# A change to a kernel

A Trainium2 kernel in Tile for eight cores. Each change is traced through the code before it is run; then its result is given, and at the end why.

## The inputs

From the reference program:

~~~python
D_MODEL = 1024
BATCH = 1
SEQ = 512
DEPTH = 2
N_MIXERS = 2
N_A = (DEPTH + 1) // 2
N_B = DEPTH // 2
HG_EXPAND = 128
HG_HEADS = D_MODEL // 128
HG_FDIM = HG_HEADS * HG_EXPAND
HG_VDIM = D_MODEL // HG_HEADS
HG_CHUNK = 64
FOX_HEAD_DIM = 64
FOX_HEADS = D_MODEL // FOX_HEAD_DIM
FOX_BLOCK = 128
D_FF = 4 * D_MODEL
N_MOD = 6
EPS = 1e-6
kernel_name = "hybrid_hgrn2_fox_adaln_block"
_drawn_inputs = setup_float32
def setup_float32(seed: int = 0) -> dict:
    key = jax.random.key(0)
    ks = jax.random.split(key, 20)
    D, F = D_MODEL, HG_FDIM
    nrm = jax.random.normal
    return {
        "x": nrm(ks[0], (BATCH, SEQ, D), jnp.float32),
        "c": nrm(ks[1], (BATCH, D), jnp.float32),
        "w_mod": nrm(ks[2], (DEPTH, D, N_MOD * D), jnp.float32) * (0.5 * D ** -0.5),
        "b_mod": nrm(ks[3], (DEPTH, N_MOD * D), jnp.float32) * 0.02,
        "norm1_w": 1.0 + 0.05 * nrm(ks[4], (DEPTH, D), jnp.float32),
        "norm2_w": 1.0 + 0.05 * nrm(ks[5], (DEPTH, D), jnp.float32),
        "hg_w_in": nrm(ks[6], (N_A, D, 2 * F + 2 * D), jnp.float32) * D ** -0.5,
        "hg_w_out": nrm(ks[7], (N_A, D, D), jnp.float32) * D ** -0.5,
        "hg_lb": 0.5 * nrm(ks[8], (DEPTH + 1, F), jnp.float32),
        "hg_gn_w": 1.0 + 0.05 * nrm(ks[9], (N_A, HG_VDIM), jnp.float32),
        "fox_w_in": nrm(ks[10], (N_B, D, 4 * D + FOX_HEADS), jnp.float32) * D ** -0.5,
        "fox_b_f": jax.random.uniform(ks[11], (N_B, FOX_HEADS), jnp.float32, 1.0, 4.0),
        "fox_qn_w": 1.0 + 0.05 * nrm(ks[12], (N_B, FOX_HEAD_DIM), jnp.float32),
        "fox_kn_w": 1.0 + 0.05 * nrm(ks[13], (N_B, FOX_HEAD_DIM), jnp.float32),
        "fox_w_out": nrm(ks[14], (N_B, D, D), jnp.float32) * D ** -0.5,
        "mlp_w1": nrm(ks[15], (DEPTH, D, D_FF), jnp.float32) * D ** -0.5,
        "mlp_w2": nrm(ks[16], (DEPTH, D_FF, D), jnp.float32) * D_FF ** -0.5,
        "final_w": 1.0 + 0.05 * nrm(ks[17], (D,), jnp.float32),
    }
def setup_float32(seed=0):
    import zlib
    import numpy as np
    out = dict(_drawn_inputs(seed))
    spreads = {}
    factors = {'norm1_w': 3.949,
     'hg_lb': 8.0,
     'hg_gn_w': 4.854,
     'fox_qn_w': 21.494,
     'fox_kn_w': 8.0,
     'norm2_w': 4.5}
    for name, (base, spread) in spreads.items():
        noise = np.random.default_rng([zlib.crc32(name.encode()), seed]).standard_normal(out[name].shape)
        drawn = base * np.exp(spread * noise) if base else spread * noise
        out[name] = __import__('jax').numpy.asarray(drawn.astype(out[name].dtype))
    for name, factor in factors.items():
        out[name] = (out[name] * factor).astype(out[name].dtype)
    return out
def setup_inputs():
    return {k: jnp.asarray(v).astype(jnp.bfloat16) for k, v in setup_float32(0).items()}
~~~

## The kernel

This version passes the check below. Parts that the changes do not touch are left out, as marked.

~~~python
import numpy as np
import concourse.bass as bass
from concourse import mybir
AF = mybir.ActivationFunctionType
ALU = mybir.AluOpType
AX = mybir.AxisListType
BF = mybir.dt.bfloat16
F32 = mybir.dt.float32
G = [list(range(8))]
R8 = ("core_a", "core_b", "hbm")
EPS = 1e-6
D, S = 1024, 512
NH = 2
N = S // NH
NB = N // 128
def input_shard_spec():
    return {
        "x": (None, None, R8),
        "c": (None, R8),
        "w_mod": (None, R8, None),
        "hg_w_out": (None, None, R8),
        "hg_lb": (None, R8),
        "fox_b_f": (None, R8),
        "fox_w_out": (None, None, R8),
        "mlp_w1": (None, None, R8),
        "mlp_w2": (None, R8, None),
    }
# ... lines 28 to 45 left out
def kernel(tc, ins, outs):
    nc = tc.nc
    from contextlib import ExitStack
    es = ExitStack()
    with es:
        cp = es.enter_context(tc.tile_pool(name="cp", bufs=1))
        wk = es.enter_context(tc.tile_pool(name="wk", bufs=2))
        pp = es.enter_context(tc.tile_pool(name="pp", bufs=1, space=bass.MemoryType.PSUM))
        ET = mybir.EngineType
        with tc.manual_schedule(engines={ET.PE, ET.Activation, ET.DVE, ET.Pool, ET.SP}):
            _body(tc, nc, ins, outs, cp, wk, pp)
def _body(tc, nc, ins, outs, cp, wk, pp):
    import ml_dtypes
    C = _consts()
    V, SC, PE, PL = nc.vector, nc.scalar, nc.tensor, nc.gpsimd
    ctr = [0]
    def nm(p):
        ctr[0] += 1
        return f"{p}_{ctr[0]}"
    def sb(shape, dt=F32, name="t"):
        return cp.tile(shape, dt, name=nm(name))
    def wt(shape, dt=F32, tag="t", bufs=2):
        return wk.tile(shape, dt, name=nm(tag), tag=tag, bufs=bufs)
    def ps(tag="mm", bufs=4, shape=(128, 512), dt=F32):
        return pp.tile(list(shape), dt, name=nm(tag), tag=tag, bufs=bufs)
    def psb():
        return ps("mm", 2)
    def psf():
        return ps("fl", 1)
    def psa():
        return ps("at", 2)
    def pss():
        return ps("sm", 1)
    def pso():
        return ps("o", 2)
    def warm(n, alloc=psf):
        p = alloc()
        for _ in range(n):
            PE.matmul(p[:], lhsT=onesb[:, 0:128], rhs=onesb[:], start=True, stop=True)
# ... lines 85 to 89 left out
    def ld(out, in_):
        nc.sync.dma_start(out=out, in_=in_)
    def gate(ap):
        V.memset(ap, 0.0)
# ... lines 94 to 107 left out
    def load_hw(i):
        sec = (1, 0, 3, 2)[i]
        ld(hw[:, :, i * 128:(i + 1) * 128], hwd[:, :, bass.ds(pid_sp * 128 + sec * 1024, 128)])
# ... lines 111 to 126 left out
    AT = sb([128, 4, 128], BF, "AT")
# ... lines 128 to 149 left out
    def open_exchanges(which, tiles, views=()):
# ... lines 151 to 162 left out
    def send(key, src, a2a=False):
        cc, dst, sem = coll["cc"], coll["dst"][key], coll["sem"][key]
        if a2a:
            inc = cc.remote_dma_broadcast_einops(dst, src, remote_sem=sem, rearrange="R p S f -> S p R f")
        else:
            inc = cc.remote_dma_broadcast_einops(dst, src, remote_sem=sem, repeat="R p f -> S p R f")
        cc.wait_inc(sem, inc, acquire=[dst])
        return dst
    def big(tag):
        return wt([128, 8, N], BF, tag, 4)
    def small():
        return wt([128, 8, NB], F32, "sse", 12)
    def quarter(key, q):
        return lambda tiles: tiles[key][:].rearrange("p r f -> p (r f)").rearrange("p (q r f) -> p q r f", q=2, r=8)[:, q]
# ... lines 177 to 191 left out
    def mod_mm(l, a, b, p=None):
        o_ = a
        if p is None:
            p = pss()
            pmod_tile[0] = p
        else:
            o_ = 0
        for m in range(a, b):
            PE.matmul(p[:, m - o_:m - o_ + 1], lhsT=wmod[l][:, m * 128:(m + 1) * 128], rhs=cact[:], start=True, stop=True)
        return p[:, 0:b - o_]
    def mod_out(p):
        mine = sb([128, p.shape[1]], F32, "mmine")
        V.tensor_copy(mine[:], p)
        return mine[:]
    def mod_recv(l, a, b, every):
        msum = sb([128, b - a], F32, "msum")
        V.tensor_reduce(msum[:], every.rearrange("p r f -> p f r"), axis=AX.X, op=ALU.add)
        V.tensor_add(mod[l][:, a:b], msum[:], bmod[l][:, a:b])
    mev = send("mod0a", mod_out(mod_mm(0, 0, 16)))
    for t in (mbrow0, mbrow1, fbrow):
        PL.memset(t[:], 0.0)
# ... lines 213 to 272 left out
    def own(dst, src, k):
        tmp = sb([128, k, 8], F32, "owntmp")
        V.tensor_mul(tmp[:], src.rearrange("p (m k) -> p m k", k=8), oneh[:].unsqueeze(1).to_broadcast([128, k, 8]))
        V.tensor_reduce(dst, tmp[:], axis=AX.X, op=ALU.add)
    def split_cols(rc, nb):
        hl = wt([128, 2, nb], BF, f"hl{nb}")
        V.tensor_copy(hl[:, 0, :], rc)
        V.tensor_sub(hl[:, 1, :], rc, hl[:, 0, :])
        return hl
    def bcast_cols(p2, hl, nb):
        for b in range(nb):
            for i in range(2):
                PE.matmul(p2[:, b * 128:(b + 1) * 128], lhsT=hl[:, i, b:b + 1].to_broadcast([128, 128]), rhs=identb, start=(i == 0), stop=(i == 1))
    def stats_0(sse, nb=NB):
        ss = wt([128, nb], F32, f"ss{nb}")
        V.tensor_reduce(ss[:], sse.rearrange("p r b -> p b r"), axis=AX.X, op=ALU.add)
        var = wt([128, nb], F32, f"var{nb}")
        V.tensor_scalar(var[:], ss[:], 1.0 / D, EPS, op0=ALU.mult, op1=ALU.add)
        r = wt([128, nb], F32, f"rs{nb}")
        PL.tensor_tensor(r[:], var[:], pwr[:, 0:nb], op=ALU.pow)
        return var, r, nb
    def stats_1(a):
        var, r, nb = a
        sd = wt([128, nb], BF, f"sd{nb}")
        V.tensor_mul(sd[:], var[:], r[:])
        return r, sd, split_cols(r[:], nb)
    def stats_a(sse, nb=NB):
        return stats_1(stats_0(sse, nb))
    def stats_act(sse, nb=NB, split=True):
        ss = wt([128, nb], F32, f"ss{nb}")
        V.tensor_reduce(ss[:], sse.rearrange("p r b -> p b r"), axis=AX.X, op=ALU.add)
        lv = wt([128, nb], F32, f"var{nb}")
        SC.activation(lv[:], ss[:], AF.Ln, bias=epscol[:], scale=1.0 / D)
        r = wt([128, nb], F32, f"rs{nb}")
        SC.activation(r[:], lv[:], AF.Exp, scale=-0.5)
        sd = wt([128, nb], BF, f"sd{nb}")
        SC.activation(sd[:], lv[:], AF.Exp, scale=0.5)
        return r, sd, split_cols(r[:], nb) if split else None
    def stats_b(a, nb=NB, alloc=pss, act=True, rb=True):
# ... lines 312 to 319 left out
        if act:
            V.tensor_copy(std_row[:], p[:, 0:nb * 128])
        r_bc = wt([128, nb * 128], F32, f"r_bc{nb}", 1 if nb == 4 else 2)
        if act and rb:
            SC.activation(r_bc[:], p2[:, 0:nb * 128], AF.Copy)
        return dict(r=r[:], std_row=std_row, r_bc=r_bc, p=p, p2=p2)
    st0 = stats_0(xsse, 4)
    mod_recv(0, 0, 16, mev)
# ... lines 328 to 330 left out
    shb = {}
    def make_sh(l, i):
        t = sb([128, 8], BF, "shb")
        V.tensor_copy(t[:], mod[l][:, 24 * i:24 * i + 8])
        shb[l, i] = t
    for k in range(8):
# ... lines 337 to 340 left out
        if k == 1:
            make_sh(0, 0)
    st0 = stats_1(st0)
    def bias_cols(sh, w, chunks, ncol, rows=True, alloc=pss, defer=False):
# ... lines 345 to 348 left out
                PE.matmul(p[0:mw, m:m + 1], lhsT=w[:, k, m * 128:m * 128 + mw], rhs=sh[:, k:k + 1], start=(k == 0), stop=(k == 7))
        if not rows:
            bf = sb([128, 4], F32, "bcolf")
            if alloc is not pss or defer:
                return bf, p
            V.tensor_copy(bf[:], p[:, 0:4])
            return bf
        bc = sb([128, 5], BF, "bcol")
        lo, hi = chunks[0], min(chunks[-1] + 1, 4)
        V.tensor_copy(bc[:, lo:hi], p[:, lo:hi])
        if chunks[-1] == 4:
            V.tensor_copy(bc[0:ncol - 512, 4:5], p[0:ncol - 512, 4:5])
        return bc
    def bias_rows(bc, r, chunks, ncol, act=False):
        p = pss()
        for m in chunks:
            if m < 4:
                PE.matmul(p[:, m * 128:(m + 1) * 128], lhsT=bc[:, m:m + 1].to_broadcast([128, 128]), rhs=identb, start=True, stop=True)
        lo, hi = chunks[0] * 128, min(chunks[-1] + 1, 4) * 128
        if act:
            SC.activation(r[0:1, lo:hi], p[0:1, lo:hi], AF.Copy)
        else:
            V.tensor_copy(r[0:1, lo:hi], p[0:1, lo:hi])
        if chunks[-1] == 4:
            mw = ncol - 512
            p = psf()
            PE.matmul(p[0:1, 0:mw], lhsT=bc[0:mw, 4:5], rhs=identb[0:mw, 0:mw], start=True, stop=True)
            SC.activation(r[0:1, 512:ncol], p[0:1, 0:mw], AF.Copy)
    def mm8(p, w, c0, cn, xa):
        for k in range(8):
            PE.matmul(p, lhsT=w[:, k, c0:c0 + cn], rhs=xa[:, k, :], start=(k == 0), stop=False)
    def r1(p, c0, cn, brow, std_row):
        PE.matmul(p, lhsT=brow[:, c0:c0 + cn], rhs=std_row[:], start=False, stop=True)
    def mm8_tok(p, w, c0, cn, xa, b):
        for k in range(8):
            PE.matmul(p, lhsT=xa[:, k, b * 128:(b + 1) * 128], rhs=w[:, k, c0:c0 + cn], start=(k == 0), stop=False)
    def r1_tok(p, c0, cn, brow, std_row, b):
        PE.matmul(p, lhsT=std_row[:, b * 128:(b + 1) * 128], rhs=brow[:, c0:c0 + cn], start=False, stop=True)
    xa = xT
    pf = psb()
    def pfk(*ks):
        for k in ks:
            PE.matmul(pf[:], lhsT=hw[:, k, 0:128], rhs=xa[:, k, :], start=(k == 0), stop=False)
    pfk(0, 1)
    bc0 = bias_cols(shb[0, 0], hw, [0, 1], 512)
    pfk(2, 3, 4, 5, 6, 7)
    st = stats_b(st0, 4)
    r_bc, std_row, r = st["r_bc"], st["std_row"], st["r"]
    bias_rows(bc0, hbrow, [0, 1], 512)
    pq = psb()
    def pqk(*ks):
        for k in ks:
            PE.matmul(pq[:], lhsT=hw[:, k, 128:256], rhs=xa[:, k, :], start=(k == 0), stop=False)
    pqk(0, 1, 2, 3)
    r1(pf[:], 0, 128, hbrow, std_row)
    zf = sb([128, S], F32, "zf4")
    for h in range(NH):
        sl = slice(h * N, (h + 1) * N)
        V.tensor_mul(zf[:, sl], pf[:, sl], r_bc[:, sl])
        SC.activation(zf[:, sl], zf[:, sl], AF.Tanh, scale=0.5)
    bc1 = bias_cols(shb[0, 0], hw, [2, 3], 512)
    pqk(4, 5, 6, 7)
    bias_rows(bc1, hbrow, [2, 3], 512)
    r1(pq[:], 128, 128, hbrow, std_row)
    T = sb([128, S], F32, "T4")
    V.tensor_scalar(T[:], zf[:], fb[:], fa[:], op0=ALU.mult, op1=ALU.add)
    KLs = [wt([128, S], BF, "KL4", 8)]
    SC.activation(KLs[0][:], zf[:], AF.Identity, bias=ka[:], scale=kb[:])
    tots = [T]
    for lev in range(1, 8):
        nt = wt([128, S >> lev], F32, f"tot{lev}", 1)
        t3 = tots[-1][:].rearrange("p (n two) -> p n two", two=2)
        PL.tensor_mul(nt[:], t3[:, :, 0], t3[:, :, 1])
        tots.append(nt)
    def tview(t, b_):
        return t[:].rearrange("p (n two b) -> p n two b", two=2, b=b_)
    def grow(src, lev, side, tag, bufs):
        b_ = 1 << (lev - 1)
        n2 = S // (2 * b_)
        t3 = tots[lev - 1][:].rearrange("p (n two) -> p n two", two=2)
        dst = wt([128, S], BF, tag, bufs)
        V.tensor_mul(tview(dst, b_)[:, :, side, :], tview(src, b_)[:, :, side, :], t3[:, :, 1 - side:2 - side].to_broadcast([128, n2, b_]))
        SC.activation(tview(dst, b_)[:, :, 1 - side, :], tview(src, b_)[:, :, 1 - side, :], AF.Copy)
        return dst
    def klev():
        lev = len(KLs)
        if lev < 8:
            KLs.append(grow(KLs[-1], lev, 0, "KL4", 8))
    klev()
    zq = wt([128, S], BF, "zq4", 1)
    V.tensor_mul(zq[:], pq[:], r_bc[:])
    tq = wt([128, S], BF, "tq4", 1)
    SC.activation(tq[:], zq[:], AF.Tanh, scale=0.5)
    klev()
    klev()
    v = sb([128, 4, 128], BF, "v4")
    pvs = []
    for i in range(2):
        pv = psa()
        for b in range(2 * i, 2 * i + 2):
            mm8_tok(pv[:, (b % 2) * 128:(b % 2 + 1) * 128], hw, 384, 128, xa, b)
            r1_tok(pv[:, (b % 2) * 128:(b % 2 + 1) * 128], 384, 128, hbrow, std_row, b)
        pvs.append(pv)
    QR = wt([128, S], BF, "QR4", 3)
    V.scalar_tensor_tensor(QR[:], tq[:], 1.0, zq[:], op0=ALU.add, op1=ALU.mult)
    q2 = wt([128, S], BF, "QR4", 3)
    V.tensor_mul(q2[:], QR[:], T[:])
    pa = [psb() for _ in range(2)]
    pmod = mod_mm(0, 16, 48)
    pcol = pmod_tile[0][:, 64:75]
    PE.matmul(pcol, lhsT=rows2[:], rhs=identb[0:11, 0:11], start=True, stop=True)
    def diag(lev, q, k):
        for g in range(16):
            blk, i = g // 4, g % 4
            o_ = (blk % 2) * 192 + lev * 32
            PE.matmul(pa[blk // 2][32 * i:32 * i + 32, o_:o_ + 32], lhsT=k[:, g * 32:(g + 1) * 32], rhs=q[:, g * 32:(g + 1) * 32], start=True, stop=True, tile_position=(0, 32 * i))
    diag(0, QR, KLs[0])
    QR = q2
    p67 = pso()
    pg = psf()
    def pgk(k):
        PE.matmul(pg[:], lhsT=hw[:, k, 256:384], rhs=xa[:, k, :], start=(k == 0), stop=False)
    for lev in range(1, 8):
        nQ = grow(QR, lev, 1, "QR4", 3)
        klev()
        KL = KLs[lev - 1]
        if lev <= 5:
            diag(lev, QR, KL)
            pgk(lev - 1)
        elif lev == 6:
            for g in range(8):
                o_ = (g // 2) * 32
                PE.matmul(p67[64 * (g % 2):64 * (g % 2) + 32, o_:o_ + 32], lhsT=KL[:, g * 64:g * 64 + 32], rhs=QR[:, g * 64 + 32:g * 64 + 64], start=True, stop=True, tile_position=(0, 64 * (g % 2)))
        else:
            for g in range(4):
                PE.matmul(p67[0:64, 128 + g * 64:192 + g * 64], lhsT=KL[:, g * 128:g * 128 + 64], rhs=QR[:, g * 128 + 64:g * 128 + 128], start=True, stop=True)
        QR = nQ
    KL = KLs[7]
    tot = tots[7]
    bl = lambda t, i: t[:, i * 128:(i + 1) * 128]
    q3 = sb([128, 128], BF, "q3")
    PL.tensor_scalar(q3[:], bl(QR, 3), tot[:, 2:3], None, op0=ALU.mult)
    k0 = sb([128, 128], BF, "k0")
    PL.tensor_scalar(k0[:], bl(KL, 0), tot[:, 1:2], None, op0=ALU.mult)
    px = pso()
    for i in range(2):
        PE.matmul(bl(px, i), lhsT=bl(KL, 2 * i), rhs=bl(QR, 2 * i + 1), start=True, stop=True)
    pgk(5)
    pgk(6)
    for i in range(2):
        SC.activation(AT[64 * i:64 * i + 32, :, 64 * i + 32:64 * i + 64], p67[64 * i:64 * i + 32, 0:128].rearrange("p (b t) -> p b t", b=4), AF.Copy)
    SC.activation(AT[0:64, :, 64:128], p67[0:64, 128:384].rearrange("p (b t) -> p b t", b=4), AF.Copy)
    x01 = sb([128, 2, 128], BF, "x01")
    def put_v(b):
        SC.activation(v[:, b, :], pvs[b // 2][:, (b % 2) * 128:(b % 2 + 1) * 128], AF.Copy, scale=r[:, b:b + 1])
    put_v(0)
    put_v(1)
    SC.activation(x01[:], px[:, 0:256].rearrange("p (i t) -> p i t", i=2), AF.Copy)
    put_v(2)
    put_v(3)
    am = sb([128, 4, 6, 32], F32, "am")
    a32 = sb([128, 4, 32], BF, "a32")
    zg = sb([128, S], BF, "zg4")
    tg = sb([128, S], BF, "tg4")
    gatet = sb([128, S], BF, "gate4")
    half = lambda t, h: t[:, h * N:(h + 1) * N]
    def fine_mask(i):
        V.tensor_mul(am[:, 2 * i:2 * i + 2, :, :], pa[i][:, 0:384].rearrange("p (b l t) -> p b l t", b=2, l=6), maskb.unsqueeze(1).to_broadcast([128, 2, 6, 32]))
    def fine_sum(i):
        with nc.allow_low_precision(reason="one level is nonzero per entry"):
            V.tensor_reduce(a32[:, 2 * i:2 * i + 2, :], am[:, 2 * i:2 * i + 2, :, :].rearrange("p b l t -> p b t l"), axis=AX.X, op=ALU.add)
    def fine_put(i):
        for j in range(4):
            sl = slice(32 * j, 32 * j + 32)
            V.tensor_copy(AT[sl, 2 * i:2 * i + 2, sl], a32[sl, 2 * i:2 * i + 2, :])
    def gate_z(h):
        V.tensor_mul(half(zg, h), half(pg, h), half(r_bc, h))
        SC.activation(half(tg, h), half(zg, h), AF.Tanh, scale=0.5)
    po = [None] * NH
    o = [None] * NH
    def out_blocks(h):
        po[h] = pso()
        for b in range(2):
            blk = 2 * h + b
            mm = [(v[:, blk, :], AT[:, blk, :])]
            if b == 1:
                mm.append((v[:, blk - 1, :], x01[:, h, :]))
            if h == 1:
                mm += [(v[:, i, :], xh[:, i, b * 128:(b + 1) * 128]) for i in range(2)]
            for i, (l_, r_) in enumerate(mm):
                PE.matmul(bl(po[h], b), lhsT=l_, rhs=r_, start=(i == 0), stop=(i == len(mm) - 1))
        sq = wt([128, N], BF, "sq")
        SC.activation(sq[:], po[h][:, 0:N], AF.Square)
        return sq
    def out_stat(sq):
        pm = pss()
        for b in range(NB):
            PE.matmul(pm[:, b:b + 1], lhsT=bl(sq, b), rhs=onesb[:, 0:1], start=True, stop=True)
        ms = wt([128, NB], F32, "oms")
        V.tensor_scalar(ms[:], pm[:, 0:NB], 1.0 / 128.0, EPS, op0=ALU.mult, op1=ALU.add)
        rso = wt([128, NB], F32, "rso")
        PL.tensor_tensor(rso[:], ms[:], pwr[:, 0:NB], op=ALU.pow)
        return rso
    def out_bc(rso):
        hl = split_cols(rso[:], NB)
        pb = psa()
        bcast_cols(pb, hl, NB)
        return pb
    def out_send0(pb):
        gg = wt([128, N], F32, "gg")
        for b in range(2):
            V.scalar_tensor_tensor(bl(gg, b), bl(pb, b), gnh[:], bl(gatet, b), op0=ALU.mult, op1=ALU.mult)
        for b in range(2):
            o2 = wt([128, 128], BF, "o2q")
            V.tensor_mul(o2[:], bl(po[0], b), bl(gg, b))
            oq[b] = send(f"o0q{b}", o2[:])
    def gate_t(h):
        V.scalar_tensor_tensor(half(gatet, h), half(tg, h), 1.0, half(zg, h), op0=ALU.add, op1=ALU.mult)
    fine_mask(0)
    fine_sum(0)
    fine_put(0)
    fine_mask(1)
    sq0 = out_blocks(0)
    ph = psa()
    for i, kk in enumerate((k0[:], bl(KL, 1))):
        for j, qq in enumerate((bl(QR, 2), q3[:])):
            PE.matmul(bl(ph, 2 * i + j), lhsT=kk, rhs=qq, start=True, stop=True)
    xh = sb([128, 2, 256], BF, "xh")
    SC.activation(xh[:], ph[:].rearrange("p (i t) -> p i t", i=2), AF.Copy)
    fine_sum(1)
    mine0 = mod_out(pmod)
    cols2 = sb([128, 11], F32, "cols2")
    V.tensor_copy(cols2[:], pcol)
    gnh = sb([128, 1], F32, "gnh")
    V.tensor_scalar(gnh[:], cols2[:, 8:9], 0.5, None, op0=ALU.mult)
    fine_put(1)
    rso0 = out_stat(sq0)
    pgk(7)
    r1(pg[:], 256, 128, hbrow, std_row)
    mev = send("mod0b", mine0)
    sq1 = out_blocks(1)
    gate_z(0)
    pmod1 = psb()
    mod_mm(1, 0, 16, pmod1)
    pb0 = out_bc(rso0)
    gate_z(1)
    gate_t(0)
    rso1 = out_stat(sq1)
    warm(3, psb)
    mod_mm(1, 16, 32, pmod1)
    out_send0(pb0)
    gate_t(1)
    warm(2, psb)
    pb1 = out_bc(rso1)
    mod_mm(1, 32, 48, pmod1)
    msum0 = sb([128, 32], F32, "msum")
    V.tensor_reduce(msum0[:], mev.rearrange("p r f -> p f r"), axis=AX.X, op=ALU.add)
    nwtmp = sb([128, 4, 8], F32, "owntmp")
    V.tensor_mul(nwtmp[:], cols[:, 96:128].rearrange("p (m k) -> p m k", k=8), oneh[:].unsqueeze(1).to_broadcast([128, 4, 8]))
    V.tensor_add(mod[0][:, 16:48], msum0[:], bmod[0][:, 16:48])
    gg1 = wt([128, N], F32, "gg")
    V.scalar_tensor_tensor(gg1[:], pb1[:, 0:N], gnh[:], half(gatet, 1), op0=ALU.mult, op1=ALU.mult)
    own_nw = sb([128, 4], F32, "own_nw")
    V.tensor_reduce(own_nw[:], nwtmp[:], axis=AX.X, op=ALU.add)
    o2 = wt([128, N], BF, "o2")
    V.tensor_mul(o2[:], po[1][:, 0:N], gg1[:])
    o[1] = send("o1", o2[:])
    modo = [sb([128, 6], F32, "modo") for _ in range(2)]
    Aown = {}
    def make_A(l, i, w):
        t = sb([128, 1], F32, "Aown")
        V.tensor_scalar(t[:], modo[l][:, 3 * i + 1:3 * i + 2], 1.0, None, op0=ALU.add)
        V.tensor_mul(t[:], t[:], w)
        Aown[l, i] = t
    own(modo[0][:], mod[0][:], 6)
    make_sh(0, 1)
    make_A(0, 1, own_nw[:, 2:3])
    kncol = cols2[:, 10:11]
    fw = wt([128, 8, 514], BF, "xf", 1)
    fwd = ins["fox_w_in"][0].rearrange("(k p) c -> p k c", p=128)
    causb = cst2[:, 0:128]
    bdb = cst2[:, 128:256]
    selb = cst2[:, 256:512].rearrange("p (h m) -> p h m", h=2)
    def load_fw(i):
        sec = (0, 1, 3, 2)[i]
        gate(fw[0:1, 0, i * 128:i * 128 + 1])
        ld(fw[:, :, i * 128:(i + 1) * 128], fwd[:, :, bass.ds(pid_sp * 128 + sec * 1024, 128)])
    w1.append(wt([128, 8, 512], BF, "hw1", 1))
    dcat = sb([128, 2, 128], BF, "dcat")
    diagfw = dcat[:, 0, :]
    gcat = sb([128, 2, 128], BF, "gcat")
    xres = {h: xown[:, h * N:(h + 1) * N] for h in range(NH)}
    xe, sse, gr2s, recvs, r2s = {}, {}, {}, {}, {}
    def sumsq(x, h, alloc=pss):
        nb = 1 if h in ("q0", "q1") else NB
        if alloc is not pss:
            yield
        sq = wt([128, nb * 128], BF, "sq" if nb == NB else "sqq")
        SC.activation(sq[:], x, AF.Square)
        yield
        p = alloc()
        for b in range(nb):
            PE.matmul(p[:, b:b + 1], lhsT=sq[:, b * 128:(b + 1) * 128], rhs=onesb[:, 0:1], start=True, stop=True)
        ssp = wt([128, nb], F32, f"ssp{nb}")
        V.tensor_copy(ssp[:], p[:, 0:nb])
        sse[h] = send(f"t{h}", ssp[:])
    def send_x(h, A, alloc=pss, act=False):
        x = xres[h]
        xa = wt([128, N], BF, "xa")
        if act:
            SC.activation(xa[:], x, AF.Copy, scale=A)
        else:
            V.tensor_scalar(xa[:], x, A, None, op0=ALU.mult)
        xe[h] = send(f"x{h}", xa[:])
        if act:
            yield
        yield from sumsq(x, h, alloc)
    def send_final(h):
        x = xa = xres[h]
        n = 128 if h in ("q0", "q1") else N
        yield
        p = pso()
        for b in range(n // 128):
            PE.matmul(p[:, b * 128:(b + 1) * 128], lhsT=xa[:, b * 128:(b + 1) * 128], rhs=diagfw, start=True, stop=True)
        xt = wt([128, n], BF, "xt" if n == N else "xtq")
        V.tensor_copy(xt[:], p[:, 0:n])
        xe[h] = send(f"x{h}", xt[:])
        yield from sumsq(x, h)
    def outproj(h, w, g, A, alloc=pso, split=False, act=False):
        p = alloc()
        for q in oq if o[h] is None else ():
            for k in range(8):
                PE.matmul(p[:, q * 128:(q + 1) * 128], lhsT=w[:, k, :], rhs=oq[q][:, k, :], start=(q == 0 and k == 0), stop=(q == 1 and k == 7))
        for k in range(8) if o[h] is not None else ():
            if split and k == 4:
                yield
            PE.matmul(p[:, 0:N], lhsT=w[:, k, :], rhs=o[h][:, k, :], start=(k == 0), stop=(k == 7))
        yield
        xn = wt([128, N], F32, "xn", 2)
        V.scalar_tensor_tensor(xn[:], p[:, 0:N], g, xres[h], op0=ALU.mult, op1=ALU.add)
        xres[h] = xn[:]
        yield from send_x(h, A, act=act)
    def mlpsum(h, A, alloc=pss):
        p = pso()
        n = 128 if h in ("q0", "q1") else N
        for k in range(8):
            PE.matmul(p[:, 0:n], lhsT=identb, rhs=recvs[h][:, k, :], start=(k == 0), stop=(k == 7))
        if alloc is not pss:
            yield
        y = wt([128, n], F32, "tf")
        V.tensor_mul(y[:], p[:, 0:n], gr2s[h])
        if alloc is not pss:
            yield
        xn = wt([128, n], F32, "xn2", 2) if A is not None else wt([128, n], BF, "xa" if n == N else "xaq")
        V.tensor_add(xn[:], y[:], xres[h])
        xres[h] = xn[:]
        if alloc is not pss:
            yield
        yield from (send_final(h) if A is None else send_x(h, A, alloc))
    def x_tokens(h):
        xb = wt([128, N], BF, "varrow")
        PL.tensor_copy(xb[:], xres[h])
        yield
        p = pso()
        for b in range(NB):
            PE.matmul(p[:, b * 256:(b + 1) * 256], lhsT=xb[:, b * 128:(b + 1) * 128], rhs=dcat[:].rearrange("p a b -> p (a b)"), start=True, stop=True)
        xT = wt([128, 512], F32, "ms", 1)
        SC.activation(xT[:], p[:], AF.Copy)
        r2s["x"] = xT[:].rearrange("p (b a f) -> p b a f", b=NB, a=2)
    def tok_sum(q, h):
        xT, r2, k_ = r2s["x"], r2s[h][:, q:q + 1], f"q{q}"
        pA, pB = pso(), psa()
        for i, p in ((1, pB), (0, pA)):
            for k in range(8):
                PE.matmul(p[:, 0:128], lhsT=recvs[k_][:, k, :], rhs=gcat[:, i, :], start=(k == 0), stop=(k == 7))
        xs = wt([128, N], F32, "zf")[:, 0:128]
        V.scalar_tensor_tensor(xs, pB[:, 0:128], r2, xT[:, q, 1, :], op0=ALU.mult, op1=ALU.add)
        sq = wt([128, N], BF, "sq")[:, 0:128]
        ssp = wt([128, 1], F32, "ssp1")
        SC.activation(sq, xs, AF.Square, accum_out=ssp[:])
        sse[k_] = send(f"t{k_}", ssp[:])
        xt = wt([128, 128], BF, "xtq")
        V.scalar_tensor_tensor(xt[:], pA[:, 0:128], r2, xT[:, q, 0, :], op0=ALU.mult, op1=ALU.add)
        xe[k_] = send(f"x{k_}", xt[:])
    bcol0 = [None]
    def mlp(h, l, brow, g, alloc, early, quarters=False, banks=None):
        xa = xe[h]
        a2 = wt([128, 4, N], BF, "a2")
        pl = [alloc() for _ in range(2)] if banks is None else {}
        st, zt = {}, {}
        def z(m):
            if m % 2 == 0:
                zt[0] = wt([128, 512], BF, "ar")
            t = zt[0][:, (m % 2) * N:(m % 2 + 1) * N]
            V.scalar_tensor_tensor(t, st["std_row"][:], (brow or bcol0[0])[:, m:m + 1], pl[m][:, 0:N], op0=ALU.mult, op1=ALU.add)
            V.scalar_tensor_tensor(a2[:, m, :], t, 0.0, t, op0=ALU.max, op1=ALU.mult)
        def zpair():
            zt[0] = wt([128, 512], BF, "ar")
            for m in range(2):
                V.scalar_tensor_tensor(zt[0][:, m * N:(m + 1) * N], st["std_row"][:], (brow or bcol0[0])[:, m:m + 1], pl[m][:, 0:N], op0=ALU.mult, op1=ALU.add)
            for m in range(2):
                t = zt[0][:, m * N:(m + 1) * N]
                V.scalar_tensor_tensor(a2[:, m, :], t, 0.0, t, op0=ALU.max, op1=ALU.mult)
        def up(m, ks=range(8)):
            if banks is not None:
                if ks[0] == 0:
                    pl[m] = banks[m]()
                for k in ks:
                    PE.matmul(pl[m][:, 0:N], lhsT=w1[l][:, k, m * 128:(m + 1) * 128], rhs=xa[:, k, :], start=(k == 0), stop=(k == 7))
                return
            for k in ks:
                PE.matmul(pl[m // 2][:, (m % 2) * N:(m % 2 + 1) * N], lhsT=w1[l][:, k, m * 128:(m + 1) * 128], rhs=xa[:, k, :], start=(k == 0 and m % 2 == 0), stop=False)
        def act(i):
            for j in range(2):
                m = 2 * i + j
                PE.matmul(pl[i][:, j * N:(j + 1) * N], lhsT=brow[:, m * 128:(m + 1) * 128], rhs=st["std_row"][:], start=False, stop=(j == 1))
            ar = wt([128, 512], BF, "ar")
            SC.activation(ar[:], pl[i][:], AF.Relu)
            V.tensor_mul(a2[:, 2 * i:2 * i + 2, :], ar[:], ar[:])
        up(0, range(4))
        yield "u0"
        if l and not quarters:
            up(0, range(4, 8))
            yield "u0"
        sta = stats_act(sse[h], split=quarters) if l else stats_0(sse[h])
        if not l or quarters:
            up(0, range(4, 8))
        yield "u0"
        if not l:
            sta = stats_1(sta)
        if early is True:
            st.update(stats_b(sta))
        up(1, range(4))
# ... lines 782 to 814 left out
        def make_gr2():
            V.scalar_tensor_tensor(gr2[:], st["r_bc"][:], g, st["r_bc"][:], op0=ALU.mult, op1=ALU.mult)
        part = wt([128, 8, N], BF, "part", 1)
        if quarters:
            tq = [slice(q * 128, (q + 1) * 128) for q in range(2)]
            pq_ = [part[:].rearrange("p r f -> p (r f)").rearrange("p (q r f) -> p q r f", q=2, r=8)[:, q] for q in range(2)]
            def down(p, q, m0, n, kk):
                for kh in (kk[:2], kk[2:]):
                    for j in range(n):
                        for k in kh:
                            PE.matmul(p[:, j * 128:(j + 1) * 128], lhsT=w2[l][:, k, (m0 + j) * 128:(m0 + j + 1) * 128], rhs=a2[:, k, tq[q]], start=(k == 0 and j == 0), stop=(k == 3 and j == n - 1))
            def dst(q, m0, n):
                return pq_[q][:, m0:m0 + n, :].rearrange("p r f -> p (r f)")
# ... lines 828 to 853 left out
        def down(p, i, kk):
            for j in range(2):
                m = 2 * i + j
                for k in kk:
                    PE.matmul(p[:, j * N:(j + 1) * N], lhsT=w2[l][:, k, m * 128:(m + 1) * 128], rhs=a2[:, k, :], start=(k == 0 and j == 0), stop=(k == 3 and j == 1))
# ... lines 859 to 888 left out
    class fox_proj:
        def __init__(s, h, brow):
            s.h, s.brow, s.xa, s.t0 = h, brow, xe[h], h * N
        def v(s, b):
            if b == 0:
                s.pv = psb()
            for k in range(8):
                PE.matmul(s.pv[:, b * 130:b * 130 + 130], lhsT=s.xa[:, k, b * 128:(b + 1) * 128], rhs=fw[:, k, 384:514], start=(b == 0 and k == 0), stop=False)
        def st0(s):
            s.st = stats_0(sse[s.h])
        def k(s, a=0, b=8):
            if a == 0:
                s.pk = [psf() if s.h else psb(), None]
            for k in range(a, b):
                PE.matmul(s.pk[0][:, 0:N], lhsT=fw[:, k, 128:256], rhs=s.xa[:, k, :], start=(k == 0), stop=False)
        def st1(s):
            s.st = stats_1(s.st)
        def st1a(s):
            var, r, nb = s.st
            s.sd = wt([128, nb], BF, f"sd{nb}")
            V.tensor_mul(s.sd[:], var[:], r[:])
        def st1b(s):
            var, r, nb = s.st
            s.hl = wt([128, 2, nb], BF, f"hl{nb}")
            V.tensor_copy(s.hl[:, 0, :], r[:])
        def st1c(s):
            var, r, nb = s.st
            V.tensor_sub(s.hl[:, 1, :], r[:], s.hl[:, 0, :])
            s.st = (r, s.sd, s.hl)
        def st2(s, part=None):
            if part in (None, 0):
                st = stats_b(s.st, alloc=pso if s.h else pss, act=part is None)
                s.r_bc, s.std_row, s.r, s.sp_, s.p2 = st["r_bc"], st["std_row"], st["r"], st["p"], st["p2"]
            if part == 1:
                V.tensor_copy(s.std_row[:], s.sp_[:, 0:N])
            if part == 2:
                SC.activation(s.r_bc[:], s.p2[:, 0:N], AF.Copy)
        def zp(s):
            for b in range(NB):
                PE.matmul(s.pv[:, b * 130:b * 130 + 130], lhsT=s.std_row[:, b * 128:(b + 1) * 128], rhs=s.brow[:, 384:514], start=False, stop=(b == NB - 1))
            s.zz = wt([128, NB, 2], F32, "zz")
        def z(s):
            s.zp()
            s.zv(0)
            s.zv(1)
            s.za()
        def var(s):
            s.varrow = wt([128, N], BF, "varrow")
            V.tensor_mul(s.varrow[:], s.std_row[:], s.std_row[:])
        def zv(s, b):
            if 1:
                V.scalar_tensor_tensor(s.zz[:, b, :], s.pv[:, b * 130 + 128:b * 130 + 130], s.r[:, b:b + 1], bfbc[:], op0=ALU.mult, op1=ALU.add)
        def za(s, i=None):
            if i != 1:
                s.az = wt([128, NB, 2], F32, "az")
                V.scalar_tensor_tensor(s.az[:], s.zz[:], -1.0, s.zz[:], op0=ALU.mult, op1=ALU.max)
            if i != 0:
                V.tensor_scalar(s.zz[:], s.zz[:], 0.0, None, op0=ALU.min)
        def q(s, a=0, b=8):
            if a == 0:
                s.pk[1] = psb() if s.h else psa()
            for k in range(a, b):
                PE.matmul(s.pk[1][:, 0:N], lhsT=fw[:, k, 0:128], rhs=s.xa[:, k, :], start=(k == 0), stop=False)
        def kb(s, i=0):
            PE.matmul(s.pk[i][:, 0:N], lhsT=s.brow[:, 128 - 128 * i:256 - 128 * i], rhs=s.std_row[:], start=False, stop=True)
        def sq(s, i):
            if i == 0:
                s.sqt = wt([128, 512], BF, "osq4", 1)
            SC.activation(s.sqt[:, i * N:(i + 1) * N], s.pk[i][:, 0:N], AF.Square)
        def ls(s, i):
            if i == 0:
                SC.activation(s.az[:], s.az[:], AF.Exp, scale=-1.0)
            else:
                SC.activation(s.az[:], s.az[:], AF.Ln, bias=1.0)
        def vf(s):
            for b in range(NB):
                SC.activation(vF[:, s.h * NB + b, :].rearrange("p (h c) -> p h c", h=2)[:, :, 0:64], s.pv[:, b * 130:b * 130 + 128].rearrange("p (h c) -> p h c", h=2), AF.Copy, scale=s.r[:, b:b + 1])
# ... lines 966 to 978 left out
        def F2(s):
            s.pF = pss()
            PE.matmul(s.pF[:, 0:4], lhsT=trif[:], rhs=s.src[:, 0:4], start=True, stop=False)
            PE.matmul(s.pF[:, 0:4], lhsT=onecol[:].to_broadcast([128, 128]), rhs=s.src[:, 4:8], start=False, stop=True)
        def g(s, a, b):
            if a == 0:
                s.pg = pso()
            for k in range(a, b):
                PE.matmul(s.pg[:, 0:N], lhsT=fw[:, k, 256:384], rhs=s.xa[:, k, :], start=(k == 0), stop=(k == 7))
        def pm(s, i):
            sl = slice(i * N, (i + 1) * N)
            PE.matmul(s.pk[i][:, N:2 * N], lhsT=bdb, rhs=s.sqt[:, sl], start=True, stop=False)
            PE.matmul(s.pk[i][:, N:2 * N], lhsT=epsmat[:], rhs=s.varrow[:], start=False, stop=True)
        def ms(s, i, j=None):
            if i == 0 and j != 1:
                s.mst = wt([128, 512], F32, "ms", 1)
            sl = slice(i * N, (i + 1) * N)
            if j != 1:
                SC.activation(s.mst[:, sl], s.pk[i][:, N:2 * N], AF.Ln)
            if j != 0:
                SC.activation(s.mst[:, sl], s.mst[:, sl], AF.Exp, scale=-0.5)
        def Fc(s):
            s.fc = wt([128, NB, 2], F32, "Fc")
            V.tensor_copy(s.fc[:], s.pF[:, 0:2 * NB].rearrange("p (b h) -> p b h", h=2))
            s.splt = splts[s.h]
            V.tensor_copy(s.splt[:, :, 0:2], s.pF[:, 0:2 * NB].rearrange("p (b h) -> p b h", h=2))
        def sp(s):
            hi, mid, lo = (s.splt[:, :, 2 * i:2 * i + 2] for i in range(3))
            res = wt([128, NB, 2], F32, "fsrc2")
            PL.tensor_sub(res[:], s.fc[:], hi)
            PL.tensor_sub(mid, s.fc[:], hi)
            PL.tensor_sub(lo, res[:], mid)
        def kn(s, i):
            sl = slice(64 * i, 64 * i + 64)
            V.scalar_tensor_tensor(kT[i][sl, s.t0:s.t0 + N], s.pk[0][sl, 0:N], kncol[sl, :], s.mst[sl, 0:N], op0=ALU.mult, op1=ALU.mult)
        def qn(s):
            qns[s.h] = wt([128, N], BF, "qn")
            V.scalar_tensor_tensor(qns[s.h][:], s.pk[1][:, 0:N], qncol[:], s.mst[:, N:2 * N], op0=ALU.mult, op1=ALU.mult)
        def nf(s):
            pF = pss()
            for b in range(NB):
                PE.matmul(pF[:, b * 128:(b + 1) * 128], lhsT=s.splt[:, b, :], rhs=identb, start=True, stop=True)
            SC.activation(nf[:, s.t0:s.t0 + N], pF[:, 0:N], AF.Copy)
        def sg0(s):
            s.zg = wt([128, N], F32, "zf")
            V.tensor_mul(s.zg[:], s.pg[:, 0:N], s.r_bc[:])
        def sge(s):
            SC.activation(s.zg[:], s.zg[:], AF.Exp, bias=nbg[:], scale=-1.0)
        def sg1(s, e=PL):
            if e is PL:
                s.sge()
            e.tensor_scalar(s.zg[:], s.zg[:], 1e15, 1.0, op0=ALU.min, op1=ALU.add)
        def sg2(s, i):
            if i == 0:
                SC.activation(s.zg[:], s.zg[:], AF.Ln)
            else:
                s.gate = wt([128, N], BF, "gate")
                SC.activation(s.gate[:], s.zg[:], AF.Exp, scale=-1.0)
        def sg1p(s):
            PL.tensor_scalar(s.zg[:], s.zg[:], 1e15, 1.0, op0=ALU.min, op1=ALU.add)
    class fox_attn:
        def __init__(s, h):
            s.h, s.qn, s.first = h, qns[h], True
            s.tiles = [[(b, 0), (b, 1)] for b in range(NB)] if h == 0 else [[(b, hd)] for b in range(NB) for hd in range(2)]
            s.S, s.X = {}, {}
            s.po = None
        def dims(s, i):
            b = s.tiles[i][0][0]
            qb = s.h * NB + b
            return len(s.tiles[i]), b, qb, (qb + 1) * 128
        def score(s, i, alloc):
            n, b, qb, L = s.dims(i)
            p = alloc()
            for j, (_, hd) in enumerate(s.tiles[i]):
                pj = p[:, j * L:(j + 1) * L]
                PE.matmul(pj, lhsT=s.qn[:, b * 128:(b + 1) * 128], rhs=kT[hd][:, 0:L], start=True, stop=False)
                PE.matmul(pj, lhsT=selb[:, hd, :], rhs=nf[:, 0:L], start=False, stop=False)
                PE.matmul(p[:, j * L + L - 128:(j + 1) * L], lhsT=identb, rhs=causb, start=False, stop=True)
            s.S[i] = p
        def mx(s, i):
            n, b, qb, L = s.dims(i)
            p = s.S[i]
            nmx = wt([128, 2], F32, "nmx", 4)
            V.tensor_reduce(nmx[:, 0:n], p[:, 0:n * L].rearrange("p (j l) -> p j l", j=n), axis=AX.X, op=ALU.max, negate=True)
            s.S[i] = (p, nmx)
        def ex(s, i):
            n, b, qb, L = s.dims(i)
            p, nmx = s.S[i]
            pr = wt([128, S], BF, "pr", 3)
            ls = wt([128, 2], F32, "ls", 4)
            for j in range(n):
                SC.activation(pr[:, j * L:(j + 1) * L], p[:, j * L:(j + 1) * L], AF.Exp, bias=nmx[:, j:j + 1], accum_out=ls[:, j:j + 1])
            s.S[i] = (pr, ls)
        def rcp(s, i):
            n, b, qb, L = s.dims(i)
            pr, ls = s.S[i]
            rl = wt([128, 2], F32, "rl", 4)
            V.reciprocal(rl[:, 0:n], ls[:, 0:n])
            s.S[i] = (pr, rl)
        def norm(s, i, rcp=True):
            if rcp:
                s.rcp(i)
            n, b, qb, L = s.dims(i)
            pr, rl = s.S[i]
            dgs = []
            for j in range(n):
                dg = wt([128, 128], BF, "dg", 4)
                V.tensor_scalar(dg[:], identb, rl[:, j:j + 1], None, op0=ALU.mult)
                dgs.append(dg)
            s.S[i] = (pr, dgs)
        def probs(s, i):
            n, b, qb, L = s.dims(i)
            pr, dgs = s.S[i]
            pt = psa()
            for j in range(n):
                for kb_ in range(qb + 1):
                    c0 = j * L + kb_ * 128
                    PE.matmul(pt[:, c0:c0 + 128], lhsT=pr[:, c0:c0 + 128], rhs=dgs[j][:], start=True, stop=True)
            s.S[i] = pt
        def pt(s, i, e=None):
            n, b, qb, L = s.dims(i)
            pT = wt([128, S], BF, "pT", 3)
            if e is V:
                V.tensor_copy(pT[:, 0:n * L], s.S[i][:, 0:n * L])
            else:
                SC.activation(pT[:, 0:n * L], s.S[i][:, 0:n * L], AF.Copy)
            s.X[i] = pT
        def outp(s, i):
            n, b, qb, L = s.dims(i)
            if s.po is None:
                s.po = pso()
            for j, (_, hd) in enumerate(s.tiles[i]):
                for kb_ in range(qb + 1):
                    c0 = j * L + kb_ * 128
                    PE.matmul(s.po[:, b * 128:(b + 1) * 128], lhsT=vF[:, kb_, 128 * hd:128 * hd + 128], rhs=s.X[i][:, c0:c0 + 128],
                              start=s.first, stop=(i == len(s.tiles) - 1 and j == n - 1 and kb_ == qb))
                    s.first = False
        def outq(s, i, alloc):
            n, b, qb, L = s.dims(i)
            s.pob = alloc()
            for j, (_, hd) in enumerate(s.tiles[i]):
                for kb_ in range(qb + 1):
                    c0 = j * L + kb_ * 128
                    PE.matmul(s.pob[:, 0:128], lhsT=vF[:, kb_, 128 * hd:128 * hd + 128], rhs=s.X[i][:, c0:c0 + 128],
                              start=(j == 0 and kb_ == 0), stop=(j == n - 1 and kb_ == qb))
        def ogq(s, i):
            og = wt([128, 128], BF, "o2q")
            V.tensor_mul(og[:], s.pob[:, 0:128], s.gate[:, i * 128:(i + 1) * 128])
            oq[i] = send(f"o0q{i}", og[:])
        def og(s):
            og = wt([128, N], BF, "o2")
            V.tensor_mul(og[:], s.po[:, 0:N], s.gate[:])
            o[s.h] = send(f"o{s.h}", og[:])
    def final(h):
        nb = 1 if h in ("q0", "q1") else NB
        ss = wt([128, nb], F32, f"ss2{nb}")
        V.tensor_reduce(ss[:], sse[h].rearrange("p r b -> p b r"), axis=AX.X, op=ALU.add)
        r = wt([128, nb], F32, f"fr{nb}")
        SC.activation(r[:], ss[:], AF.Ln, bias=epscol[:], scale=1.0 / D)
        SC.activation(r[:], r[:], AF.Exp, scale=-0.5)
        yield
        ev = xe[h].rearrange("p r (b f) -> p b r f", b=nb)
        for b in range(nb):
            if b:
                yield
            ot = ots[:, 2 + int(h[1]) if nb == 1 else b]
            if h == "q1":
                V.tensor_scalar(ot[:, 0:7, :], ev[:, b, 0:7, :], r[:, b:b + 1], None, op0=ALU.mult)
                SC.activation(ot[:, 7:8, :], ev[:, b, 7:8, :], AF.Copy, scale=r[:, b:b + 1])
            else:
                V.tensor_scalar(ot[:], ev[:, b, :, :], r[:, b:b + 1], None, op0=ALU.mult)
            t0 = (N + 128 * int(h[1]) if nb == 1 else h * N) + b * 128
            nc.sync.dma_start(out=outs[0][0, t0:t0 + 128, :], in_=ot.rearrange("p r f -> p (r f)"))
    def step(g, n=1):
        for _ in range(n):
            if next(g, 0) == 0:
                return False
        return True
    def run(g):
        while step(g):
            pass
    op = [outproj(h, ho, modo[0][:, 2:3], Aown[0, 1][:], pso) for h in range(NH)]
    A4 = [0, 1, 2, 3]
    A5 = [0, 1, 2, 3, 4]
    step(op[0])
    pbias = bias_cols(shb[0, 1], w1[0], A4, 512, False, pss, True)
    step(op[0])
    bcol0[0] = pbias[0]
    V.tensor_copy(bcol0[0][:], pbias[1][:, 0:4])
    run(op[0])
    step(op[1])
    mev1 = send("mod1", mod_out(pmod1[:, 0:48]))
    step(op[1])
    m0 = mlp(0, 0, None, modo[0][:, 5:6], psb, False, False, (pso, pso, psf, psb))
    step(m0, 2)
    run(op[1])
    load_fw(0)
    gate(fw[0:1, 0, 512:513])
    ld(fw[:, :, 512:514], fwd[:, :, bass.ds(pid_sp * 2 + 4096, 2)])
    load_fw(1)
    load_fw(2)
    load_fw(3)
    gate(w1[1][0:1, 0, 0:1])
    ld(w1[1][:], ins["mlp_w1"][1].rearrange("(k p) c -> p k c", p=128))
    open_exchanges("B", {"a0": big("exB"), "x0": big("exB"), "a1": big("exB"), "x1": big("exB"), "t0": small(), "t1": small()})
    step(m0)
    mod_recv(1, 0, 48, mev1)
    step(m0, 3)
    own(modo[1][:], mod[1][:], 6)
    qncol = sb([128, 1], F32, "qncol")
    V.tensor_scalar(qncol[:], cols2[:, 9:10], 0.125, None, op0=ALU.mult)
    trif = sb([128, 128], F32, "trif")
    V.tensor_copy(trif[:], cst2[:, 512:640])
    onecol = sb([128, 1], F32, "onecol")
    V.memset(onecol[:], 1.0)
    own_fw = sb([128, 1], F32, "own_fw")
    own(own_fw[:], cols2[:, 0:8], 1)
    V.tensor_scalar(diagfw, identb, own_fw[:], None, op0=ALU.mult)
    PL.tensor_copy(dcat[:, 1, :], identb)
    for hd in range(2):
        PL.memset(kT[hd][64 - 64 * hd:128 - 64 * hd, :], 0.0)
    PL.memset(vF[:], 0.0)
    m1 = mlp(1, 0, None, modo[0][:, 5:6], psa, True, False, (psa, psa, psb, pso))
    step(m1, 2)
    step(m0, 3)
    run(m0)
    step(m1)
    make_A(1, 0, own_nw[:, 1:2])
    make_A(1, 1, own_nw[:, 3:4])
    make_sh(1, 0)
    make_sh(1, 1)
    gate(w2[1][0:1, 0, 0:1])
    ld(w2[1][:], ins["mlp_w2"][1].rearrange("(k p) c -> p k c", p=128))
    step(m1)
    bc = bias_cols(shb[1, 0], fw, A5, 514)
    step(m1)
    bias_rows(bc, fbrow, A5, 514, True)
    V.tensor_scalar(nbg[:], bc[:, 2:3], -1.0, None, op0=ALU.mult)
    step(m1)
    s0 = mlpsum(0, Aown[1, 0][:])
    step(s0)
    step(m1, 2)
    run(s0)
    run(m1)
    SC.preload_act_table_set("natural_log_exp_and_others")
    s1 = mlpsum(1, Aown[1, 0][:], psa)
    f0 = fox_proj(0, fbrow)
    f0.v(0)
    f0.st0()
    f0.v(1)
    f0.k()
    f0.st1()
    f0.st2()
    f0.var()
    f0.g(0, 3)
    step(s1)
    f0.kb(0)
    f0.sq(0)
    f0.zp()
    f0.q(0, 4)
    f0.pm(0)
    f0.q(4, 8)
    f0.kb(1)
    step(s1)
    f0.zv(0)
    f0.zv(1)
    step(s1)
    f0.za(0)
    step(s1)
    f0.za(1)
    f0.ms(0, 0)
    f0.ls(0)
    f0.ls(1)
    f0.sq(1)
    f0.ms(0, 1)
    step(s1)
    f0.F1()
    bcol1, pbias = bias_cols(shb[1, 1], w1[1], A4, 512, False, psf)
    f0.F2()
    f0.pm(1)
    f0.vf()
    f0.ms(1)
    f0.kn(0)
    f0.Fc()
    f0.sp()
    V.tensor_copy(bcol1[:], pbias[:, 0:4])
    run(s1)
    f0.kn(1)
    f0.g(3, 8)
    f0.qn()
    f0.sg0()
    f1 = fox_proj(1, fbrow)
    f0.nf()
    f1.v(0)
    f0.sge()
    a0 = fox_attn(0)
    a0.score(0, psa)
    f1.k(0, 3)
    f1.st0()
    a0.mx(0)
    a0.ex(0)
    a0.score(1, psa)
    f1.st1a()
    f1.st1b()
    f1.st1c()
    open_exchanges("C", {"o0": big("exA"), "o1": big("exA"), "x0": big("exA"), "x1": big("exA"), "t0": small(), "t1": small()},
                   {f"o0q{q}": quarter("o0", q) for q in range(2)})
    o[0] = None
    a0.mx(1)
    a0.ex(1)
    f1.k(3, 8)
    f1.st2(0)
    f1.v(1)
    a0.norm(0)
    f0.sg1(V)
    a0.probs(0)
    f0.sg2(0)
    a0.pt(0)
    f0.sg2(1)
    a0.gate = f0.gate
    f1.st2(1)
    f1.kb(0)
    f1.sq(0)
    a0.norm(1)
    f1.var()
    f1.zp()
    f1.zv(0)
    f1.zv(1)
    a0.outq(0, pso)
    a0.ogq(0)
    f1.za()
    a0.probs(1)
    a0.pt(1)
    f1.pm(0)
    f1.ms(0, 0)
    f1.ls(0)
    f1.ms(0, 1)
    f1.ls(1)
    f1.st2(2)
    f1.q(0, 3)
    a0.outq(1, psa)
    a0.ogq(1)
    f1.F1()
    f1.q(3, 8)
    f1.kb(1)
    f1.sq(1)
    f1.F2()
    f1.pm(1)
    f1.ms(1)
    f1.kn(0)
    f1.Fc()
    f1.sp()
    for i in range(2):
        PL.tensor_scalar(gcat[:, i, :], dcat[:, i, :], modo[1][:, 5:6], None, op0=ALU.mult)
    f1.kn(1)
    op = [outproj(h, fo, modo[1][:, 2:3], Aown[1, 1][:], pso) for h in range(NH)]
    step(op[0])
    f1.nf()
    f1.g(0, 4)
    f1.qn()
    a1 = fox_attn(1)
    step(op[0])
    f1.vf()
    a1.score(0, psa)
    a1.mx(0)
    a1.ex(0)
    a1.score(1, psa)
    a1.mx(1)
    f1.g(4, 8)
    f1.sg0()
    a1.ex(1)
    f1.sge()
    f1.sg1p()
    a1.score(2, psf)
    a1.score(3, psb)
    a1.norm(0)
    a1.probs(0)
    a1.pt(0)
    a1.mx(2)
    run(op[0])
    a1.ex(2)
    a1.norm(1)
    a1.mx(3)
    a1.ex(3)
    m0 = mlp(0, 1, bcol1, modo[1][:, 5:6], psb, False, False, (psb, psb, psf, psa))
    step(m0)
    a1.probs(1)
    a1.pt(1)
    a1.outp(0)
    a1.norm(2)
    a1.norm(3)
    step(m0)
    a1.probs(2)
    a1.pt(2)
    f1.sg2(0)
    step(m0)
    step(m0)
    a1.outp(1)
    a1.probs(3)
    a1.pt(3, V)
    a1.outp(2)
    f1.sg2(1)
    a1.gate = f1.gate
    step(m0)
    a1.outp(3)
# ... lines 1384 to 1423 left out
~~~

## The check

Each version is built for the chip and then run in the instruction-level simulator with its race detector on. The run must end, and the outputs must be finite and agree with the reference within bounds. A version can fail by a data race, a semaphore race, a deadlock, NaN or inf, wrong values, a read of memory that it has not written, or a refusal by the build. The simulator fills memory that was never written with NaN and refuses most reads of bytes that still belong to an earlier tile. Tile gives a tile its slot at its first write; tiles of one tag take their slots in the order in which the code first writes them, while other ready work may be reordered; a deadlock over slots is found when the kernel is built.

## Change 1, to the kernel above

~~~diff
--- before.py
+++ after.py
@@ -521,8 +521,8 @@
         for j in range(4):
             sl = slice(32 * j, 32 * j + 32)
             V.tensor_copy(AT[sl, 2 * i:2 * i + 2, sl], a32[sl, 2 * i:2 * i + 2, :])
-    def gate_z(h):
-        V.tensor_mul(half(zg, h), half(pg, h), half(r_bc, h))
+    def gate_z(h, e=V):
+        e.tensor_mul(half(zg, h), half(pg, h), half(r_bc, h))
         SC.activation(half(tg, h), half(zg, h), AF.Tanh, scale=0.5)
     po = [None] * NH
     o = [None] * NH
@@ -576,13 +576,13 @@
     xh = sb([128, 2, 256], BF, "xh")
     SC.activation(xh[:], ph[:].rearrange("p (i t) -> p i t", i=2), AF.Copy)
     fine_sum(1)
+    fine_put(1)
+    rso0 = out_stat(sq0)
     mine0 = mod_out(pmod)
     cols2 = sb([128, 11], F32, "cols2")
     V.tensor_copy(cols2[:], pcol)
     gnh = sb([128, 1], F32, "gnh")
     V.tensor_scalar(gnh[:], cols2[:, 8:9], 0.5, None, op0=ALU.mult)
-    fine_put(1)
-    rso0 = out_stat(sq0)
     pgk(7)
     r1(pg[:], 256, 128, hbrow, std_row)
     mev = send("mod0b", mine0)
@@ -591,18 +591,18 @@
     pmod1 = psb()
     mod_mm(1, 0, 16, pmod1)
     pb0 = out_bc(rso0)
-    gate_z(1)
     gate_t(0)
     rso1 = out_stat(sq1)
     warm(3, psb)
     mod_mm(1, 16, 32, pmod1)
     out_send0(pb0)
-    gate_t(1)
+    gate_z(1)
     warm(2, psb)
     pb1 = out_bc(rso1)
     mod_mm(1, 32, 48, pmod1)
     msum0 = sb([128, 32], F32, "msum")
     V.tensor_reduce(msum0[:], mev.rearrange("p r f -> p f r"), axis=AX.X, op=ALU.add)
+    gate_t(1)
     nwtmp = sb([128, 4, 8], F32, "owntmp")
     V.tensor_mul(nwtmp[:], cols[:, 96:128].rearrange("p (m k) -> p m k", k=8), oneh[:].unsqueeze(1).to_broadcast([128, 4, 8]))
     V.tensor_add(mod[0][:, 16:48], msum0[:], bmod[0][:, 16:48])
@@ -1185,6 +1185,7 @@
     mod_recv(1, 0, 48, mev1)
     step(m0, 3)
     own(modo[1][:], mod[1][:], 6)
+    make_sh(1, 0)
     qncol = sb([128, 1], F32, "qncol")
     V.tensor_scalar(qncol[:], cols2[:, 9:10], 0.125, None, op0=ALU.mult)
     trif = sb([128, 128], F32, "trif")
@@ -1205,7 +1206,6 @@
     step(m1)
     make_A(1, 0, own_nw[:, 1:2])
     make_A(1, 1, own_nw[:, 3:4])
-    make_sh(1, 0)
     make_sh(1, 1)
     gate(w2[1][0:1, 0, 0:1])
     ld(w2[1][:], ins["mlp_w2"][1].rearrange("(k p) c -> p k c", p=128))
~~~

### Trace

1. The hunks in order.
 - `gate_z(h, e=V)` gains an engine parameter; it touches `zg`, `pg` (tag "fl", 1 slot), `r_bc` and `tg`.
 - `fine_put(1)` and `rso0 = out_stat(sq0)` move above `mine0 = mod_out(pmod)` and the `cols2`/`gnh` copies; this touches `a32`, `AT`, PSUM tag "sm" (1 slot) and wk tags "oms" and "rso".
 - `gate_z(1)` moves below `out_send0(pb0)`, and `gate_t(1)` moves below the `msum0` reduce; these touch `zg`, `tg`, `gatet` and `pg`.
 - `make_sh(1, 0)` moves up to just after `own(modo[1][:], ...)`; it touches `mod[1]` and a fresh `shb` tile.

2. First hunk: does any caller pass another engine, such as GpSimd on PSUM operand `pg`? The printed calls are `gate_z(0)` and `gate_z(1)`, so `e=V` holds, and VectorE may read PSUM. One PSUM input (`pg`) beside one SBUF input (`r_bc`) is legal.

3. Second hunk, the operands. `fine_put(1)` reads `a32[sl, 2:4, :]`, written by `fine_sum(1)` just above. `out_stat(sq0)` reads `sq`, written by `SC.activation(sq[:], po[h][:, 0:N], AF.Square)` in `out_blocks(0)`. Both inputs exist before the moved lines.

4. Second hunk, the slots. `pss()` is `ps("sm", 1)`: one slot. `pmod = mod_mm(0, 16, 48)` is called with `p=None`, so it executes `p = pss()` and fills columns 0 to 31 by matmul. `pcol = pmod_tile[0][:, 64:75]` is in the same tile and receives the `rows2` matmul. The tile's readers are `V.tensor_copy(mine[:], p)` inside `mod_out(pmod)` and `V.tensor_copy(cols2[:], pcol)`. Until both have run, the "sm" slot belongs to this tile.

5. Who takes "sm" next? `diag` uses `pa` (tag "mm"), `p67`, `px` and `po` use "o", `pg` uses "fl", and `pvs` and `ph` use "at". The next "sm" tile is therefore `pm = pss()` in `out_stat(sq0)`. Its first write is `PE.matmul(pm[:, 0:1], lhsT=bl(sq, 0), ...)`.

6. Before the change, the order on VectorE was: `mine0` copy, `cols2` copy, `gnh`, `fine_put(1)`, then `V.tensor_scalar(ms[:], pm[:, 0:NB], ...)`. The slot was freed by two copies that needed nothing from `pm`, so the chain closed.

7. After the change, the VectorE order is: four `fine_put(1)` copies, `ms` from `pm`, then the `mine0` copy, then the `cols2` copy. Can anything break the chain?
 - `ms` needs the `pm` matmuls.
 - The `pm` matmuls need the only "sm" slot.
 - That slot needs the `mine0` and `cols2` copies to finish.
 - Those copies stand behind `ms` in the VectorE stream.

8. Could the copies be lifted over `ms`? The body runs under `tc.manual_schedule(engines={ET.PE, ET.Activation, ET.DVE, ET.Pool, ET.SP})`, which names DVE and PE, so the written order stands on both. The Trainium skill's PSUM page also states that the VectorE queue is strict FIFO, so hardware does not pass a blocked instruction. No second "sm" slot exists, and no other engine reads `pmod`. The cycle of four stays closed, on the first and only pass through this code.

9. Third hunk: `gate_z(1)` still follows `r1(pg[:], 256, ...)`, the end of `pg`'s accumulation, and no "fl" tile is first written in between, since both warms use `psb`. `gate_t(1)` follows `gate_z(1)` and precedes `gg1`, which reads `half(gatet, 1)`. `out_send0(pb0)` reads `gatet` columns 0 to 255, made by `gate_t(0)`. The reduce over `mev` ahead of `gate_t(1)` waits on "mod0b", sent earlier, so it adds no loop of its own.

10. Fourth hunk: `make_sh(1, 0)` reads `mod[1][:, 0:8]`. `mod_recv(1, 0, 48, mev1)` writes columns 0 to 47 of it earlier on VectorE. Its reader, `bias_cols(shb[1, 0], fw, A5, 514)`, comes later. The name comes from a counter, so it cannot collide with another `shb` tile.

11. Weighing: the moves in the gate code and `make_sh` hold. The moved `out_stat(sq0)` wants the single "sm" bank while the reads that free it wait behind its own result on VectorE. That is certain on every schedule and is met first, when slots are assigned at build. The forecast is a deadlock over the "sm" slot.

Verdict before the run: it deadlocks (chance of passing: 3 in 100).

### Result

The version deadlocked.

~~~text
concourse.bass_interp.DeadlockException: Deadlock detected!
Tile sm_138_698 (needed by I-699, InstMatmult from kernel.py::546) is waiting for a slot of tag 'sm' of pool 'pp' (bufs=1); all of that tag's slots are held by sm_111_468.
If the tiles on a line above must be live at the same time, raise bufs= for their tag or give some of them another tag.
Core 0, ins I-700, InstMatmult from kernel.py::546 deadlocked waiting for instruction I-699, InstMatmult from kernel.py::546 to start in instruction I-700
Core 0, ins I-702, InstTensorScalarPtr from kernel.py::548 deadlocked waiting for instruction I-700, InstMatmult from kernel.py::546 to complete in instruction I-702
Core 0, ins I-702, InstTensorScalarPtr from kernel.py::548 deadlocked waiting for instruction I-699, InstMatmult from kernel.py::546 to complete in instruction I-702
Core 0, ins I-704, InstTensorTensor from kernel.py::550 deadlocked waiting for instruction I-702, InstTensorScalarPtr from kernel.py::548 to complete in instruction I-704
Core 0, ins I-706, InstTensorCopy from kernel.py::204 deadlocked waiting for instruction I-702, InstTensorScalarPtr from kernel.py::548 to start in instruction I-706
Core 0, ins I-708, InstTensorCopy from kernel.py::583 deadlocked waiting for instruction I-706, InstTensorCopy from kernel.py::204 to start in instruction I-708
Core 0, ins I-710, InstTensorScalarPtr from kernel.py::585 deadlocked waiting for instruction I-708, InstTensorCopy from kernel.py::583 to complete in instruction I-710
Core 0, ins I-711, InstMatmult from kernel.py::470 deadlocked waiting for instruction I-700, InstMatmult from kernel.py::546 to start in instruction I-711
Core 0, ins I-712, InstMatmult from kernel.py::381 deadlocked waiting for instruction I-711, InstMatmult from kernel.py::470 to start in instruction I-712
Core 0, ins I-713, InstRemoteDMABroadcastHostgenTriggerAnt from kernel.py::168 deadloc
~~~

## Trying a fix

Step 7 found this: `sm_138_698` is `pm`, `sm_111_468` is `pmod`, and copies I-706 and I-708 stand behind I-702, `ms`. `pm` needs another slot; PSUM's eight banks are allotted, but "at" has one free after `put_v(3)`, so `out_stat(sq0)` stays early.

~~~diff
--- before.py
+++ after.py
@@ -541,6 +541,6 @@
         SC.activation(sq[:], po[h][:, 0:N], AF.Square)
         return sq
-    def out_stat(sq):
-        pm = pss()
+    def out_stat(sq, alloc=pss):
+        pm = alloc()
         for b in range(NB):
             PE.matmul(pm[:, b:b + 1], lhsT=bl(sq, b), rhs=onesb[:, 0:1], start=True, stop=True)
@@ -578,5 +578,5 @@
     fine_sum(1)
     fine_put(1)
-    rso0 = out_stat(sq0)
+    rso0 = out_stat(sq0, psa)
     mine0 = mod_out(pmod)
     cols2 = sb([128, 11], F32, "cols2")
~~~

`ph` takes one "at" slot after `pvs[0]`, and `pm` takes the other after `pvs[1]`, whose last reader, `put_v(3)`, precedes the `sq0` square on ScalarE. The slots for `pb0` and `pb1` then come free once `ph` is read by the `xh` copy and `pm` by `ms`; both reads come earlier. The second `out_stat` keeps "sm", freed by then. No bank is added. The remaining risk is a fault in the moved gates that the build deadlock hid. Chance of passing: 92 in 100.

The patched version passed the check.

The pass confirms that the "sm" cycle is gone and that the six-tile sequence in "at" (`pvs[0]`, `pvs[1]`, `ph`, `pm`, `pb0`, `pb1`) builds; the patched version was not run on a chip. The patch cures the fault and keeps every move of the change. Placing both the `mod_out(pmod)` copy and the `cols2` copy ahead of `out_stat(sq0)` would also break the cycle; moving only one of them would not. The gate moves were not tested alone.

## Why change 1 failed

The deciding rule comes from the code and the message: a one-slot tag is free only when every reader of its tile, `pcol` included, has run, and `tc.manual_schedule` names `DVE`, so the written order on VectorE stays. Before the change, both reads of `pmod`'s tile, in `mod_out(pmod)` and in the `cols2` copy, stood ahead of `out_stat(sq0)`, and that order protected the slot.

On a chip. The build stops while the instructions are being ordered, so no program exists and nothing reaches a chip.

The trace in hindsight. Step 7 decided it, and its chain holds. The counts of steps 4 and 7 hold as well: 32 columns from `mod_mm(0, 16, 48)`, 11 in `64:75`, four `fine_put(1)` copies, one slot.

Step 8 read the kept order out of the arguments of `manual_schedule`, whose workings are not printed. The message settles it, since the `mod_out` copy waits for `ms` to start. Step 5's claim that `pm` is the next "sm" tile is settled by the waiting tile and the holder that the message names.

Steps 9 and 10 found the gate moves and the early `make_sh(1, 0)` sound. The patched version keeps both and passes, which agrees.

To carry over. When a block that takes a tile from a tag whose slots are all held is moved earlier under a manual schedule, list every access of the tile whose slot it must take, slices such as `pcol` included. Check that none of them waits for the new tile, whether by its place behind another instruction on its own engine or through a chain over other engines.
